# A change to a kernel

A Trainium2 kernel in Tile. Each change is traced through the code before it is run; then its result is given, and at the end why.

## The inputs

From the reference program:

~~~python
D_MODEL = 1024
BATCH = 1
SEQ = 512
DEPTH = 1
DEC_BATCH = 1
DEC_SEQ = 512
PAST_LEN = 128
MIX_WIDTH = D_MODEL
RET_WIDTH = MIX_WIDTH // 2
SSM_WIDTH = MIX_WIDTH - RET_WIDTH
RET_HEADS = 4
RET_HEAD_DIM = RET_WIDTH // RET_HEADS
RET_CHUNK = 128
ROPE_BASE = 10000.0
SSM_GROUP = 16
SSM_GROUPS = SSM_WIDTH // SSM_GROUP
SSM_STATE = 64
DT_MIN = 1e-3
DT_MAX = 1e-1
D_FF = 2816
CONV_WIDTH = 3
EPS = 1e-6
IN_WIDTH = 4 * RET_WIDTH + SSM_WIDTH
kernel_name = "hybrid_retention_s5_encoder"
_drawn_inputs = setup_inputs
def setup_inputs(seed: int = 0) -> dict:
    key = jax.random.key(seed)
    ks = jax.random.split(key, 24)
    f32 = jnp.float32
    nrm = lambda k, s, sc: jax.random.normal(k, s, f32) * sc
    n_idx = jnp.arange(SSM_STATE, dtype=f32)
    sdir = (DEPTH, 2, SSM_GROUPS)
    return {
        "x_prompt": jax.random.normal(ks[0], (BATCH, SEQ, D_MODEL), f32),
        "x_sample": jax.random.normal(ks[1], (DEC_BATCH, DEC_SEQ, D_MODEL), f32),
        "norm_mix": 1.0 + nrm(ks[2], (DEPTH, D_MODEL), 0.02),
        "w_in": nrm(ks[3], (DEPTH, D_MODEL, IN_WIDTH), D_MODEL ** -0.5),
        "ret_gn_gain": 1.0 + nrm(ks[4], (DEPTH, RET_WIDTH), 0.02),
        "s5_lambda_re": -0.5 + nrm(ks[5], sdir + (SSM_STATE,), 0.01),
        "s5_lambda_im": math.pi * n_idx + nrm(ks[6], sdir + (SSM_STATE,), 0.01),
        "s5_log_dt": jax.random.uniform(ks[7], sdir, f32, math.log(DT_MIN), math.log(DT_MAX)),
        "s5_B_re": nrm(ks[8], sdir + (SSM_STATE, SSM_GROUP), (2 * SSM_GROUP) ** -0.5),
        "s5_B_im": nrm(ks[9], sdir + (SSM_STATE, SSM_GROUP), (2 * SSM_GROUP) ** -0.5),
        "s5_C_re": nrm(ks[10], sdir + (SSM_GROUP, SSM_STATE), SSM_STATE ** -0.5),
        "s5_C_im": nrm(ks[11], sdir + (SSM_GROUP, SSM_STATE), SSM_STATE ** -0.5),
        "s5_D": nrm(ks[12], (DEPTH, SSM_WIDTH), 1.0),
        "s5_glu_w": nrm(ks[13], (DEPTH, SSM_WIDTH, SSM_WIDTH), SSM_WIDTH ** -0.5),
        "s5_glu_b": nrm(ks[14], (DEPTH, SSM_WIDTH), 0.01),
        "w_out": nrm(ks[15], (DEPTH, MIX_WIDTH, D_MODEL), MIX_WIDTH ** -0.5),
        "norm_ffn": 1.0 + nrm(ks[16], (DEPTH, D_MODEL), 0.02),
        "w_up": nrm(ks[17], (DEPTH, D_MODEL, 2 * D_FF), D_MODEL ** -0.5),
        "conv_w": nrm(ks[18], (DEPTH, CONV_WIDTH, 2 * D_FF), CONV_WIDTH ** -0.5),
        "conv_b": nrm(ks[19], (DEPTH, 2 * D_FF), 0.01),
        "w_down": nrm(ks[20], (DEPTH, D_FF, D_MODEL), D_FF ** -0.5),
        "norm_final": 1.0 + nrm(ks[21], (D_MODEL,), 0.02),
    }
def setup_inputs(seed=0):
    import zlib
    import numpy as np
    out = dict(_drawn_inputs(seed))
    spreads = {}
    factors = {'norm_mix': 2.988,
     'ret_gn_gain': 6.801,
     's5_lambda_re': 200.0,
     's5_C_im': 110.152,
     's5_glu_b': 189.086,
     'norm_ffn': 10.848,
     'conv_b': 21.665,
     'norm_final': 20.689,
     's5_lambda_im': 39.32,
     's5_log_dt': 40.664,
     's5_B_re': 55.352,
     's5_B_im': 52.728,
     's5_C_re': 64.0}
    for name, (base, spread) in spreads.items():
        noise = np.random.default_rng([zlib.crc32(name.encode()), seed]).standard_normal(out[name].shape)
        drawn = base * np.exp(spread * noise) if base else spread * noise
        out[name] = __import__('jax').numpy.asarray(drawn.astype(out[name].dtype))
    for name, factor in factors.items():
        out[name] = (out[name] * factor).astype(out[name].dtype)
    return out
~~~

## The kernel

This version passes the check below. Parts that the changes do not touch are left out, as marked.

~~~python
import math
from contextlib import ExitStack
import numpy as np
import concourse.bass as bass
import concourse.tile as tile
from concourse import mybir
from concourse._compat import with_exitstack
F32 = mybir.dt.float32
F32R = mybir.dt.float32r
I32 = mybir.dt.int32
AF = mybir.ActivationFunctionType
ALU = mybir.AluOpType
PSUM = bass.MemoryType.PSUM
DRAM = bass.MemoryType.DRAM
P = 128
NK = 8
NT = 1024
NH = 4
NG = 32
NF = 22
# ... lines 21 to 35 left out
def trunk_kernel(ctx: ExitStack, tc: tile.TileContext, xT, w_in, w_out, w_up, w_dn, w_glu, vec, s5p, s5d, cst, gain, outT):
    nc = tc.nc
    V, A, G, T = nc.vector, nc.scalar, nc.gpsimd, nc.tensor
    cp = ctx.enter_context(tc.tile_pool(name="cp", bufs=1))
    wp = ctx.enter_context(tc.tile_pool(name="wp", bufs=2))
# ... lines 41 to 44 left out
    def slot(dt, name):
        return gp.tile([P, NT], dt, tag="g", name=name)
    def bank(tag, name):
        return pp.tile([P, 512], F32, tag="pb", name=name, bufs=8)
    def mm(out, lhsT, rhs, start, stop):
        T.matmul(out, lhsT, rhs, start=start, stop=stop, skip_group_check=True)
    def mm3(out, aH, aL, bH, bL, start, stop):
        mm(out, aH, bH, start, False)
        mm(out, aH, bL, False, False)
        mm(out, aL, bH, False, stop)
    def tt(out, a, b, op, eng=None):
        (eng or V).tensor_tensor(out=out, in0=a, in1=b, op=op)
    def ts(out, a, s1, op0, s2=None, op1=None):
# ... lines 58 to 61 left out
    def stt(out, a, s, b, op0, op1):
        V.scalar_tensor_tensor(out=out, in0=a, scalar=s, in1=b, op0=op0, op1=op1)
    def act(out, a, func=AF.Copy, **kw):
        A.activation(out=out, in_=a, func=func, **kw)
    def hs(h, n=P):
        return slice(h * n, (h + 1) * n)
    def wsplit(raw, name, low=None, alloc=None):
        wH = alloc(F32R, f"{name}_H") if alloc else wp.tile([P, NT], F32R, tag="wH", name=f"{name}_H")
        wL = alloc(F32R, f"{name}_L") if alloc else wp.tile([P, NT], F32R, tag="wL", name=f"{name}_L")
        act(wH, raw)
        tt(wL, raw, wH[:, :].bitcast(F32), ALU.subtract, low or G)
        return wH, wL
    def wload(src, name):
        raw = wp.tile([P, NT], F32, tag="raw", name=f"{name}_r")
        nc.sync.dma_start(out=raw, in_=src)
        return raw
    def wchunk(src, name, low=None, alloc=None):
        return wsplit(wload(src, name), name, low, alloc)
    def rsqrt(dst, src, scale, tmp=None, v=None, t=None):
# ... lines 81 to 85 left out
        for _ in range(3):
# ... lines 87 to 91 left out
    ones = cp.tile([P, P], F32, name="ones")
# ... lines 93 to 96 left out
    gmix, gffn, gfin = vecs[:, 0:8], vecs[:, 8:16], vecs[:, 16:24]
    glub = vecs[:, 24:28]
    cw = vecs[:, 28:28 + 132].rearrange("p (j f) -> p j f", j=3)
    cb = vecs[:, 160:204]
# ... lines 101 to 109 left out
    s1 = s5.enter_context(tc.tile_pool(name="s1", bufs=1))
    early = ExitStack()
    pq = early.enter_context(tc.tile_pool(name="pq", bufs=1))
# ... lines 113 to 115 left out
    def load_x(kf):
        raw = pq.tile([P, NT], F32, tag="xraw", name=f"x{kf}_r", bufs=4)
        nc.sync.dma_start(out=raw, in_=xT[kf])
        xraw[kf] = raw
    def split_x(kf):
        raw = xraw[kf]
        h, lo_ = slot(F32R, f"x{kf}_H"), slot(F32R, f"x{kf}_L")
        act(h, raw, scale=gmix[:, kf:kf + 1])
# ... lines 124 to 126 left out
    def square_x(kf):
        raw = xraw.pop(kf)
        if kf == 0:
            act(sqs, raw, AF.Square)
        else:
            sq = pq.tile([P, NT], F32, tag="sq", name=f"sq{kf}", bufs=2)
# ... lines 133 to 143 left out
        elif (j, part) not in wi:
            wi[j, part] = wchunk(w_in[2 * j + part], f"wi{j}_{part}", V if j == 0 else None)
    def project(j, kind, evac, hook=None, mid=None):
        banks = []
        for kf in range(NK):
# ... lines 149 to 155 left out
            wH, wL = wi[j, kf // 4]
# ... lines 157 to 174 left out
    def evac_u(hh):
        def f(i, ps):
            if i == 0:
                u_all.extend(slot(F32, f"u_all{2 * hh + n}") for n in range(2))
            if i % 2 or hh == 0:
                for n in range(2):
                    act(u_all[2 * hh + n][:, :].rearrange("p (g i c) -> p g i c", g=8, i=8)[:, :, 7 - i, :],
                        ps[:, hs(n)].rearrange("p (g c) -> p g c", g=8), scale=rr[:, i:i + 1])
            else:
                for n in range(2):
                    ts(u_all[2 * hh + n][:, :].rearrange("p (g i c) -> p g i c", g=8, i=8)[:, :, 7 - i, :],
                       ps[:, hs(n)].rearrange("p (g c) -> p g c", g=8), rr[:, i:i + 1], ALU.mult)
        return f
    def spill(dst, t, b, hh):
        for m in range(2):
            nc.sync.dma_start(out=dst[b // 2 - 1 + m, :, :, hs(hh, 256)],
                              in_=t[:, hs(m, 512)].rearrange("p (b f) -> p b f", b=2))
    def evac_v(hh):
        stage = [None]
        def f(b, ps):
            if b % 4 == 0:
                stage[0] = slot(F32, f"vst{hh}{b}")
            act(stage[0][:, hs(b % 4, 256)], ps, scale=rr[:, 8 + b:9 + b])
# ... lines 198 to 200 left out
    def evac_g(hh):
        stage = [None, None]
        def f(b, ps):
            if b % 4 == 0:
                stage[0], stage[1] = slot(F32, f"gst{hh}{b}"), slot(F32, f"gth{hh}{b}")
            t, th_ = stage[0][:, hs(b % 4, 256)], stage[1][:, hs(b % 4, 256)]
            act(th_, ps, AF.Tanh, scale=hr[:, b:b + 1])
            stt(t, ps, hr[:, b:b + 1], gains[:, hs(hh, 256)], ALU.mult, ALU.mult)
            stt(t, th_, 1.0, t, ALU.add, ALU.mult)
# ... lines 210 to 214 left out
    def evac_rot(kind, hh):
        def f(b, ps):
            rp, trigr = rpool
            if (kind, b) not in rot:
                rot[kind, b] = rp.tile([P, 512], F32, tag="rot", name=f"rot_{kind}{b}", bufs=17)
            t1 = rp.tile([P, 256], F32, tag="rt1", name=f"rt1_{kind}{b}{hh}", bufs=2)
            t2 = rp.tile([P, 256], F32, tag="rt2", name=f"rt2_{kind}{b}{hh}", bufs=2)
            swp = with_free(ps, 64, [[128, 2], [-64, 2], [1, 64]])
            cc = with_free(trigr[:, b, 0:64], 0, [[0, 4], [1, 64]])
            ss = with_free(trigr[:, b, 64:192], 0, [[0, 2], [64, 2], [1, 64]])
            tt(t1[:, :].rearrange("p (h d) -> p h d", h=4), ps.rearrange("p (h d) -> p h d", h=4), cc, ALU.mult)
            tt(t2[:, :].rearrange("p (h x d) -> p h x d", h=2, x=2), swp, ss, ALU.mult)
            tt(rot[kind, b][:, hs(hh, 256)], t1[:, :], t2[:, :], ALU.add, G)
        return f
    NS = 2 * NG
# ... lines 230 to 233 left out
    def s5_params():
# ... lines 235 to 237 left out
        def load_bc():
            for j, n in enumerate(("b_re", "b_im", "c_re", "c_im")):
                bst.append(slot(F32, n))
                nc.sync.dma_start(out=bst[j], in_=s5p[:, 3 * NS + j * NT:3 * NS + (j + 1) * NT])
        def sm(name):
            return pq.tile([P, NS], F32, tag=name, name=name)
        def horner(out, x, coefs):
            ts(out, x, coefs[0], ALU.mult)
            yield
            for c in coefs[1:]:
                stt(out, out, c, x, ALU.add, ALU.mult)
                yield
        def nearest(out, x, m):
            ts(out, x, m, ALU.mult)
            yield
            ts(out, out, RND, ALU.add)
            yield
            ts(out, out, RND, ALU.subtract)
            yield
        def exp_parts(x, hi_, kf, r, e):
# ... lines 258 to 260 left out
            stt(r, kf, -LN2_HI, x, ALU.mult, ALU.add)
            yield
            stt(r, kf, -LN2_LO, r, ALU.mult, ALU.add)
            yield
            yield from horner(e, r, [1.0 / 5040, 1.0 / 720, 1.0 / 120, 1.0 / 24, 1.0 / 6, 0.5, 1.0])
        def pow2(p, k):
            ts(p, k, 127.0, ALU.add, 8388608.0, ALU.mult)
            return p[:, :].bitcast(F32)
        def both(*gens):
            gens = list(gens)
            while gens:
                for g in list(gens):
                    try:
                        next(g)
# ... lines 275 to 286 left out
        stt(dt, e, 1.0, q, ALU.add, ALU.mult)
        yield
        xr, th = sm("xr"), sm("th")
        mag, em1, k1, k2 = sm("mag"), sm("em1"), sm("k1"), sm("k2")
        h2, sn, cs_ = sm("h2"), sm("sn"), sm("cs")
        s2, ct, st = sm("s2"), sm("ct"), sm("st")
        den, cr, ci, t0 = sm("den"), sm("cr"), sm("ci"), sm("t0")
        tt(xr, lre, dt, ALU.mult)
        stt(th, lim, 0.5, dt, ALU.mult, ALU.mult)
        yield
        def magnitude():
            yield from exp_parts(xr, 0.0, kf, r, e)
# ... lines 299 to 302 left out
            ts(k2, q3, 1.0, ALU.subtract)
            yield
            tt(mag, em1, q3, ALU.add)
            yield
            tt(em1, em1, k2, ALU.add)
            yield
        def angle():
            yield from nearest(k1, th, INV_PI)
            for c in (PI_1, PI_2, PI_3):
                stt(th, k1, -c, th, ALU.mult, ALU.add)
# ... lines 313 to 319 left out
            stt(sn, sn, 1.0, th, ALU.add, ALU.mult)
            yield
            ts(cs_, cs_, 1.0, ALU.add)
            yield
            stt(s2, sn, 2.0, sn, ALU.mult, ALU.mult)
            yield
            stt(st, sn, 2.0, cs_, ALU.mult, ALU.mult)
            yield
            ts(ct, s2, -1.0, ALU.mult, 1.0, ALU.add)
            yield
        def denominator():
# ... lines 331 to 334 left out
            tt(den, den, t0, ALU.add)
            yield
            V.reciprocal(out=den, in_=den)
# ... lines 338 to 345 left out
        V.memset(PR[:, 0, :], 1.0)
        V.memset(PI[:, 0, :], 0.0)
# ... lines 348 to 351 left out
        tt(nr, nr, s2, ALU.subtract)
        ni = PI[:, 1, :]
        def coefficients():
# ... lines 355 to 360 left out
            tt(cr, cr, t0, ALU.add)
# ... lines 362 to 366 left out
            tt(ci, ci, k1, ALU.subtract)
# ... lines 368 to 370 left out
        def doubling():
            for n in (1, 2, 4):
# ... lines 373 to 383 left out
                tt(orr, orr, tq[:, :n, :], ALU.subtract)
                yield
                tt(oi, oi, tq2[:, :n, :], ALU.add)
                yield
        yield from both(coefficients(), doubling())
        Vp = s1.tile([P, NS, NJ], F32, name="Vp")
        Wp = s1.tile([P, NS, NJ], F32, name="Wp")
        for d in range(2):
            gs = slice(d * NG, (d + 1) * NG)
            def src(x, rows):
# ... lines 394 to 397 left out
            act(Vp[lo, gs, :], src(PR, lo))
            act(Vp[hi, gs, :], src(PI, hi))
            act(Wp[lo, gs, :], src(PI, lo), scale=-1.0)
            act(Wp[hi, gs, :], src(PR, hi))
        a8r = s1.tile([P, NS, 2], F32, name="a8r")
        a8i = s1.tile([P, NS, 2], F32, name="a8i")
        for s in range(2):
            act(a8r[:, :, s], PR[:, 8, :])
            act(a8i[lo, :, s], PI[lo, 8, :])
            act(a8i[hi, :, s], PI[hi, 8, :], scale=-1.0)
        b_re, b_im, c_re, c_im = bst
        bbr, bbi = slot(F32, "bbr"), slot(F32, "bbi")
# ... lines 410 to 412 left out
        tt(as3(bbi), crb, as3(b_im), ALU.mult, G)
        tt(as3(bbr), crb, as3(b_re), ALU.mult)
        tt(as3(b_im), cib, as3(b_im), ALU.mult)
        tt(as3(b_re), cib, as3(b_re), ALU.mult, G)
        tt(bbr, bbr, b_im, ALU.subtract)
        tt(bbi, bbi, b_re, ALU.add)
        for t in (c_re, c_im):
            act(t[hi], t[hi], scale=-1.0)
        s5t.update(Vp=Vp, Wp=Wp, a8r=a8r, a8i=a8i, bbr=bbr, bbi=bbi, c_re=c_re, c_im=c_im)
    def s5_main():
        Vp, Wp, bbr, bbi, c_re, c_im = (s5t[n] for n in ("Vp", "Wp", "bbr", "bbi", "c_re", "c_im"))
        sp = s5.enter_context(tc.tile_pool(name="sp", bufs=1))
        bcat = sp.tile([P, NT + 16], F32, name="bcat")
        G.memset(bcat[:, NT:], 0.0)
        act(bcat[lo, 0:NT], bbr[lo])
        act(bcat[hi, 0:NT], bbi[hi])
# ... lines 429 to 432 left out
        G.memset(Xv[:, 0, :, :, 0], 0.0)
        G.memset(Xv[:, 1, :, :, 63], 0.0)
        def powers(coef_a, coef_b, gd0, j0, nj, name, eng):
            out = sp.tile([P, 4, nj, 16], F32, tag=f"pw{nj}", name=name, bufs=4)
            tmp = sp.tile([P, 4, nj, 16], F32, tag=f"pt{nj}", name=name + "t", bufs=1)
# ... lines 438 to 442 left out
            tt(o, o, t, ALU.add, eng)
            return out
        U = []
        def u_transposes():
            for n in range(8):
                if n % 2 == 0:
                    U.append(slot(F32, f"U{n // 2}"))
                ps = bank("ps", f"pu{n}")
                for j in range(4):
                    T.transpose(ps[:, hs(j)], u_all[n // 2][:, (n % 2) * 512 + j * P:(n % 2) * 512 + (j + 1) * P], ident)
                act(U[n // 2][:, hs(n % 2, 512)], ps)
# ... lines 454 to 456 left out
        def s_pieces():
            pcs = [(d, n) for n in range(8) for d in range(2)]
            bp, ls = {}, {}
            def tr(k):
                d, n = pcs[k]
                pt = bank("ps", f"pbt{d}{n}")
                for j in range(4):
                    T.transpose(pt[:, hs(j)], bp[k][:, j, :, :].rearrange("p a b -> p (a b)"), ident)
                ls[k] = sp.tile([P, 512], F32, tag="ls", name=f"ls{d}{n}", bufs=2)
                act(ls[k], pt)
            def sm_(k):
                d, n = pcs[k]
                px = bank("ps", f"px{d}{n}")
                for j in range(4):
                    mm(px[:, hs(j)], ls[k][:, hs(j)], Ug(4 * n + j), j == 0, True)
                act(Xv[:, d, 4 * n:4 * n + 4, :, (1 - d):(64 - d)],
                    px[:, :].rearrange("p (g s k) -> p g s k", g=4, s=2)[:, :, :, d:63 + d])
            for k in range(len(pcs) + 3):
                if k < len(pcs):
                    d, n = pcs[k]
                    bp[k] = powers(bbr, bbi, d * NG + 4 * n, d, 8, f"bp{d}{n}", V)
# ... lines 478 to 482 left out
        def scan():
# ... lines 484 to 488 left out
            for s in range(1, 63):
                t1 = sp.tile([P, 2, NS], F32, tag="t1", name=f"t1_{s}", bufs=2)
                t2 = sp.tile([P, 2, NS], F32, tag="t2", name=f"t2_{s}", bufs=2)
                tt(t1, ar, xs(full, s, 63 - s), ALU.mult)
                tt(t2[lo], ai[hi], xs(hi, s, 63 - s), ALU.mult)
                tt(t2[hi], ai[lo], xs(lo, s, 63 - s), ALU.mult)
                tt(t1, t1, xs(full, s + 1, 62 - s), ALU.add)
                tt(xs(full, s + 1, 62 - s), t1, t2, ALU.add)
                yield
        def taps():
            for b in range(4):
                cpw = {}
                for n in range(2):
                    for d in range(2):
                        c_ = powers(c_re, c_im, d * NG + 8 * b + 4 * n, 0, NJ, f"cz{d}{b}{n}", G)
# ... lines 504 to 507 left out
                    if n == 0:
                        pz = bank("ps", f"pz{b}")
                    for j in range(4):
                        g = 8 * b + 4 * n + j
                        q_, x_ = (g % 8) // 2, g % 2
                        rows = slice(32 * q_, 32 * q_ + 32)
                        mm(pz[rows, x_ * 240:x_ * 240 + 128], bcat[:, 512 + g * 16:512 + g * 16 + 32],
                           cpw[n, 1][:, j, 1:9, :].rearrange("p a b -> p (a b)"), x_ == 0, False)
                        mm(pz[rows, x_ * 240 + 112:x_ * 240 + 240], bcat[:, g * 16:g * 16 + 32],
                           cpw[n, 0][:, j, 0:8, :].rearrange("p a b -> p (a b)"), False, True)
                Z = sp.tile([P, 480], F32, tag="z", name=f"Z{b}", bufs=1)
                act(Z, pz[:, 0:480])
                zt = Z[:, :].rearrange("p (x w c) -> p x w c", x=2, w=15)[:, :, 7, :]
                tt(zt, zt, Dd[:, b * 32:(b + 1) * 32].rearrange("p (x c) -> p x c", x=2), ALU.add, G)
# ... lines 522 to 525 left out
        def y_load(n):
            toep = slot(F32, f"toep{n}")
# ... lines 528 to 531 left out
            for d in range(2):
                t = slot(F32, f"cy{d}{n}")
                nc.sync.dma_start(out=t[:, :].rearrange("p (g w) -> p g w", g=8), in_=c_sp[d, n])
                cl.append(t)
            s5t["y", n] = toep, cl
        def y_out():
            prev = None
            def transposes(n, ysb):
                yt = slot(F32, f"yT{n}")
                for m in range(2):
                    pt = bank("ps", f"pyt{n}{m}")
                    for j in range(4):
                        T.transpose(pt[:, hs(j)], ysb[:, hs(4 * m + j)], ident)
                    V.tensor_copy(out=yt[:, :].rearrange("p (s i) -> p i s", i=8)[:, 4 * m:4 * m + 4, :],
                                  in_=pt[:, :].rearrange("p (i s) -> p i s", i=4))
                yT.append(yt)
            for n in range(4):
                toep, cl = s5t.pop(("y", n))
                if n < 3:
                    y_load(n + 1)
                ysb = slot(F32, f"ysb{n}")
                for m in range(2):
                    py = bank("ps", f"py{n}{m}")
                    for j in range(4):
                        g = 8 * n + 4 * m + j
                        out = py[:, hs(j)]
                        mm(out, Ug(g), toep[:, hs(4 * m + j)], j == 0, False)
                        for d in range(2):
                            mm(out, Xv[:, d, g, :, :].rearrange("p s k -> p (s k)"), cl[d][:, hs(4 * m + j)], False, d == 1)
                    act(ysb[:, :].rearrange("p (i g c) -> p g i c", g=8, i=8)[:, 4 * m:4 * m + 4],
                        py[:, :].rearrange("p (g i c) -> p g i c", g=4, i=8), AF.Gelu_apprx_tanh)
                    yield
                if prev:
                    transposes(*prev)
                prev = (n, ysb)
            yield
            transposes(*prev)
        return u_transposes, s_pieces, scan, taps, y_load, y_out
    clock = [0.0]
    def main_stream():
        def first(kf):
# ... lines 573 to 580 left out
        warm = bank("ps", "warm")
        for _ in range(T_WARM):
            mm(warm[:, 0:P], ones, ones, True, True)
        raw0 = wp.tile([P, NT], F32, tag="raw", name="wi0_0_r")
        nc.sync.dma_start(out=raw0[:, 0:256], in_=w_in[0, :, 0:256])
        load_x(0)
        nc.sync.dma_start(out=raw0[:, 256:NT], in_=w_in[0, :, 256:NT])
        for kf in range(1, 4):
            load_x(kf)
        w0 = [wp.tile([P, NT], F32R, tag="w" + n, name="wi0_0_" + n) for n in "HL"]
        def first_w(c):
            act(w0[0][:, c], raw0[:, c])
            tt(w0[1][:, c], raw0[:, c], w0[0][:, c].bitcast(F32), ALU.subtract)
        first_w(slice(0, 256))
        split_x(0)
        first_w(slice(256, NT))
        wi[0, 0] = w0
        g0_ = project(0, "u", evac_u(0), hook=first)
        for kf in range(NK):
            yield next(g0_)
        def token_scale():
            pr = bank("ps", "pr")
            for i in range(8):
                mm(pr[:, i:i + 1], x_block(sqs, "u", i), ones[:, 0:1], i == 0, True)
                mm(pr[:, 8 + i:9 + i], x_block(sqs, "c", i), ones[:, 0:1], False, True)
            rsqrt(rr[:, :], pr[:, 0:16], 1.0 / NT, cp)
# ... lines 607 to 609 left out
        yield next(g1_)
        yield from g0_
        u_done.append(0)
        yield from g1_
        u_done.append(1)
# ... lines 615 to 618 left out
        yield from project(6, "c", lambda b, ps: pend.append((b, ps)))
    pend = []
    def s5_stream():
# ... lines 622 to 625 left out
        for _ in s5_params():
# ... lines 627 to 632 left out
        streams.append((max(t, clock[0]), taps_stream(taps)))
        k = 0
        for half, t0 in ((0, T_U0), (1, T_U1)):
# ... lines 636 to 639 left out
            for _ in range(4):
                next(gens)
# ... lines 642 to 644 left out
            while k < (11 if half == 0 else 19):
                next(sps)
# ... lines 647 to 651 left out
        for _ in scan():
# ... lines 653 to 659 left out
        for _ in y_out():
# ... lines 661 to 664 left out
    def taps_stream(taps):
        t = clock[0]
        for _ in taps():
            t += T_TC
            yield t
        taps_done.append(1)
# ... lines 671 to 673 left out
    while more or streams:
        if more:
            cost = next(todo, None)
# ... lines 677 to 680 left out
        while True:
# ... lines 682 to 684 left out
            it = min(due, key=lambda x: x[0])
            streams.remove(it)
            nt = next(it[1], None)
            if nt is not None:
                streams.append((nt, it[1]))
    s5.close()
    ret = ExitStack()
    rp = ret.enter_context(tc.tile_pool(name="rp", bufs=1))
    trig = slot(F32, "trig")
# ... lines 694 to 698 left out
    xi = slot(F32, "xi")
# ... lines 700 to 707 left out
    def rtile(tag, bufs, name, dt=F32):
        return rp.tile([P, 512], dt, tag=tag, name=name, bufs=bufs)
    ev = evac_rot("k", 0)
    for b, ps in pend:
        ev(b, ps)
    vch, Rst = {}, {}
    def load_v(s):
        for c2 in range(2):
            vt = slot(F32, f"vt{s}{c2}")
            nc.sync.dma_start(out=vt, in_=v_sp[2 * s + c2].rearrange("p b f -> p (b f)"))
            vch[s, 2 * c2], vch[s, 2 * c2 + 1] = vt[:, 0:512], vt[:, 512:1024]
    def kv_states(s):
        if True:
            Rs = [slot(F32, f"R{s}{n}") for n in range(3)]
            prev = {}
            for n in range(3):
                for tag, zc, order in (("f", 0, [0, 1, 2, 3]), ("b", 4, [3, 2, 1, 0])):
                    c = order[n]
                    kz = rtile("kz", 2, f"kz{tag}{s}{c}")
                    tt(hview(kz[:, :]), hview(rot["k", 4 * s + c][:, :]), bh(zt_[:, zc:zc + 4]), ALU.mult, G)
                    if n:
                        dec = rtile("misc", 2, f"dec{tag}{s}{c}")
                        tt(hview(dec[:, :]), hview(prev[tag]), bh(zt_[:, 8:12]), ALU.mult, G)
                    yield
                    pk = bank("ps", f"pk{tag}{s}{c}")
                    for h in range(NH):
                        mm(pk[:, hs(h)], kz[:, hs(h)], vch[s, c][:, hs(h)], h == 0, True)
                    st_ = Rs[n][:, hs(zc // 4, 512)]
                    if n == 0:
                        act(st_, pk)
                    else:
                        tt(st_, dec[:, :], pk[:, :], ALU.add)
                    prev[tag] = st_
                    Rst[s, tag, order[n + 1]] = st_
        yield
    def run(*gens):
# ... lines 744 to 750 stand in the diff
            h_, l_ = slot(F32R, f"y{n}_H"), slot(F32R, f"y{n}_L")
            act(h_, yT[n])
            tt(l_, yT[n][:, :], h_[:, :].bitcast(F32), ALU.subtract, G if n % 2 else V)
            yH.append(h_)
            yL.append(l_)
    def glu(o):
        if o == 0:
            wg[1] = wchunk(w_glu[1], "wg1")
        if o == 2:
# ... lines 760 to 767 stand in the diff
                ws = slice(oo * 512 + kb * P, oo * 512 + (kb + 1) * P)
                mm3(pg, wH[:, ws], wL[:, ws], yH[kb][:, fs], yL[kb][:, fs], kb == 0, kb == 3)
# ... lines 770 to 778 stand in the diff
    kvs = kv_states(0)
    for kf, _ in enumerate(project(9, "c", evac_rot("q", 1))):
        next(kvs, None)
        if 3 <= kf < 7:
            glu_split(kf - 3)
    run(kvs)
    rt = {}
    def stage_a(b):
        qk_t = [rtile("rot", 17, f"{kind}T{b}") for kind in "qk"]
        for j, kind in enumerate("qk"):
            pt = bank("pm", f"ptr{kind}{b}")
            for h in range(NH):
                T.transpose(pt[:, hs(h)], rot[kind, b][:, hs(h)], ident)
            act(qk_t[j], pt)
        c = b % 4
        qf = qb = None
        if c > 0:
            qf = rtile("qf", 2, f"qf{b}")
            tt(qf[:, :], qk_t[0][:, :], xi[:, 0:512], ALU.mult, G)
# ... lines 798 to 800 left out
        rt[b] = qk_t, qf, qb
    def stage_b(b):
        qk_t, qf, qb = rt[b]
        pst = bank("ps", f"pst{b}")
        for h in range(NH):
            mm(pst[:, hs(h)], qk_t[1][:, hs(h)], qk_t[0][:, hs(h)], h == 0, True)
        st = rtile("st", 2, f"st{b}")
        tt(st[:, :], pst[:, :], dmask[:, :], ALU.mult)
        rt[b] = st, qf, qb
    osb, ssq, rsq, gts = {}, {}, {}, {}
    def stage_c(b):
        s, c = divmod(b, 4)
        st, qf, qb = rt.pop(b)
        if b % 2 == 0:
            ssq[b // 2] = rp.tile([P, 8], F32, tag="ss", name=f"ss{b}", bufs=2)
# ... lines 816 to 818 left out
        po = bank("ps", f"po{b}")
        for h in range(NH):
            mm(po[:, hs(h)], st[:, hs(h)], vch[s, c][:, hs(h)], h == 0, False)
            if qf is not None:
                mm(po[:, hs(h)], qf[:, hs(h)], Rst[s, "f", c][:, hs(h)], False, qb is None)
            if qb is not None:
                mm(po[:, hs(h)], qb[:, hs(h)], Rst[s, "b", c][:, hs(h)], False, True)
        oc = osb[b]
        V.tensor_copy(out=oc, in_=po)
        junk = rtile("misc", 2, f"junk{b}")
        for h in range(NH):
            act(junk[:, hs(h)], po[:, hs(h)], AF.Square, accum_out=ssq[b // 2][:, 4 * (b % 2) + h:4 * (b % 2) + h + 1])
    def stage_d(s):
        rsq[s] = rp.tile([P, 8], F32, tag="rs", name=f"rs{s}", bufs=2)
        rsqrt(rsq[s][:, :], ssq[s][:, :], 1.0 / P, rp)
    def stage_e(b):
        s, c = divmod(b, 4)
        oc = osb[b]
        gt = gts[b]
        if b % 2:
            for h in range(NH):
                act(oc[:, hs(h)], oc[:, hs(h)], scale=rsq[b // 2][:, 4 * (b % 2) + h:4 * (b % 2) + h + 1])
            tt(oc, oc[:, :], gt[:, :], ALU.mult, G)
            return
        for h in range(NH):
            stt(oc[:, hs(h)], oc[:, hs(h)], rsq[b // 2][:, 4 * (b % 2) + h:4 * (b % 2) + h + 1], gt[:, hs(h)], ALU.mult, ALU.mult)
    def stage_f(b):
        oc = osb[b]
        pt = bank("pm", f"prt{b}")
# ... lines 848 to 869 stand in the diff
        if 0 <= step - 1 < 8:
            stage_b(step - 1)
        next(kvs, None)
        if step > 1:
            stage_c(step - 2)
            next(kvs, None)
        if step in (3, 5, 7):
            stage_d(step // 2 - 1)
            stage_e(step - 3)
            stage_e(step - 2)
        if step in (5, 6, 7, 8):
            stage_f(step - 5)
    wo[1] = wchunk(w_out[1], "wo1")
    stage_c(7)
# ... lines 884 to 1015 stand in the diff
            aH, aL = acts[fb]
            mm3(pd, wH[:, hs(o)], wL[:, hs(o)], aH[:, cs], aL[:, cs], start and fb == fbs[0], stop and fb == fbs[-1])
    def final(q):
        qs = hs(q, 256)
        sq3 = slot(F32, f"sq3{q}")
        for o in range(8):
            sq = sq3[:, 0:256] if o == 0 else sq3[:, 768:NT] if o == 7 else sq3[:, hs(1 + o % 2, 256)]
            act(sq, acc[o][:, qs], AF.Square)
            if 0 < o < 7:
                tt(sq3[:, 0:256], sq3[:, 0:256], sq, ALU.add, G)
            yield
        yield
        pr = bank("ps", f"pr3{q}")
        for i in range(2):
            mm(pr[:, i:i + 1], sq3[:, hs(i)], ones[:, 0:1], i == 0, False)
        for i in range(2):
            mm(pr[:, i:i + 1], sq3[:, hs(6 + i)], ones[:, 0:1], False, True)
        rt_ = cp.tile([P, 2], F32, tag="rt3", name=f"rt3{q}", bufs=2)
        rsqrt(rt_[:, :], pr[:, 0:2], 1.0 / NT, cp)
        rb = []
        for i in range(2):
            rb.append(cp.tile([P, P], F32, tag="rb", name=f"rb3{q}{i}", bufs=4))
            ts(rb[i], ones, rt_[:, i:i + 1], ALU.mult)
        for o in range(8):
            act(acc[o][:, qs], acc[o][:, qs], scale=gfin[:, o:o + 1])
            if o % 4 == 3:
                yield
        pb = bank("ps", f"pb3{q}")
        for i in range(2):
            mm(pb[:, hs(i)], rb[i], ident, i == 0, True)
        R3 = sq3[:, 256:512]
        act(R3, pb[:, 0:256])
        for o in range(8):
            if o in (2, 4, 7):
                tt(acc[o][:, qs], acc[o][:, qs], R3, ALU.mult, G)
            else:
                tt(acc[o][:, qs], pb[:, 0:256], acc[o][:, qs], ALU.mult)
            nc.sync.dma_start(out=outT[o, :, qs], in_=acc[o][:, qs])
            if o % 4 == 3:
                yield
# ... lines 1056 to 1065 stand in the diff
    for q in (2, 3):
# ... lines 1067 to 1073 stand in the diff
                next(g_, None)
# ... lines 1075 to 1080 stand in the diff
T_U1 = 48.0
T_SP = 2.0
T_SC = 1.37
# ... lines 1084 to 1090 stand in the diff
    n = np.arange(P)
    c = np.zeros((P, 2444), f)
    c[:, 0:128] = np.eye(P, dtype=f)
    inv = (f(10000.0) ** (-np.arange(64, dtype=f) / f(64))).astype(f)
    t = (np.arange(4)[None, :] * P + n[:, None]).astype(f)
    ang = t[:, :, None] * inv[None, None, :]
    sn = np.sin(ang)
    c[:, 128:896] = np.concatenate([np.cos(ang), -sn, sn], -1).reshape(P, 768)
    lg = np.log1p(-2.0 ** (-5.0 - np.arange(NH)))
    sc = 128.0 ** -0.5
    diff = np.abs(n[:, None] - n[None, :])
    c[:, 896:1408] = (np.exp(lg[None, :, None] * diff[:, None, :]) * sc).reshape(P, 512)
    c[:, 1408:1920] = np.exp(lg[:, None] * (n + 1.0)[None, :]).reshape(1, 512)
    c[:, 1920:2432] = np.exp(lg[:, None] * (128.0 - n)[None, :]).reshape(1, 512)
    c[:, 2432:2436] = np.exp(lg[None, :] * (127.0 - n)[:, None]) * sc
# ... lines 1106 to 1108 left out
def _arrange(a):
    c = np.ascontiguousarray
    x = np.concatenate([a["x_prompt"], a["x_sample"]], 0)
    x = x.reshape(NT, NK, P).transpose(1, 2, 0)
# ... lines 1113 to 1115 left out
    w_in = w[order].reshape(20, P, NT)
    def tiles(m, nb):
        return m.reshape(-1, P, nb, P).transpose(2, 1, 0, 3).reshape(nb, P, -1)
    w_glu = tiles(a["s5_glu_w"][0], 4).reshape(2, 2, P, 512).transpose(0, 2, 1, 3).reshape(2, P, NT)
# ... lines 1120 to 1128 left out
    ldt = np.broadcast_to(a["s5_log_dt"][0].reshape(1, 64), (P, 64))
    bb = [dup(a[n][0].transpose(2, 0, 1, 3).reshape(64, NT)) for n in ("s5_B_re", "s5_B_im")]
    cc = [dup(a[n][0].transpose(3, 0, 1, 2).reshape(64, NT)) for n in ("s5_C_re", "s5_C_im")]
    s5p = np.concatenate([lam(a["s5_lambda_re"]), lam(a["s5_lambda_im"]), ldt] + bb + cc, 1)
    s5d = np.zeros((4, 32, 4, 2, 16), np.float32)
    d = a["s5_D"][0].reshape(4, 4, 2, 16)
    for k in range(16):
        s5d[:, k, :, :, k] = d[:, :, :, k].transpose(1, 0, 2)
    return {
        "xT": c(x), "w_in": c(w_in), "w_out": c(tiles(a["w_out"][0], 8)), "w_up": c(tiles(a["w_up"][0], 44)),
        "w_dn": c(a["w_down"][0].reshape(NF, P, NT)), "w_glu": c(w_glu), "vec": c(vec), "s5p": c(s5p),
        "s5d": c(s5d.reshape(P, 128)), "cst": _consts(),
        "gain": c(np.broadcast_to(a["ret_gn_gain"][0][None, :], (P, 512))),
    }
def kernel(**inputs):
# ... lines 1144 to 1150 stand in the diff
    with tile.TileContext(nc, schedule_with_timeline_sim=True) as tc:
        trunk_kernel(tc, *args)
    r = _run(nc, [{f"in_{n}": v for n, v in arrays.items()}], core_ids=[0])
    y = r.results[0]["out_T"].reshape(NT, 2, 512).transpose(1, 2, 0)
    return np.ascontiguousarray(y[0:1]), np.ascontiguousarray(y[1:2])
~~~

## The check

Each version is built for the chip and then run in the instruction-level simulator with its race detector on. The run must end, and the outputs must be finite and agree with the reference within bounds. A version can fail by a data race, a semaphore race, a deadlock, NaN or inf, wrong values, a read of memory that it has not written, or a refusal by the build. The simulator fills memory that was never written with NaN and refuses most reads of bytes that still belong to an earlier tile. Tile gives a tile its slot at its first write; tiles of one tag take their slots in the order in which the code first writes them, while other ready work may be reordered; a deadlock over slots is found when the kernel is built. The race detector takes semaphore waits and drains, with what follows from them, as order. Queue order serves between TensorE's matmuls and transposes, except in the row-tile case below; on another engine it does not order a compute instruction's write after an earlier compute instruction's read, whatever the distance. It also counts as data races, when nothing orders them, two engines on one PSUM bank and 32-partition quadrant, reads included; two matmuls from different row tiles of one tiling mode into one bank and quadrant; and two Pool instructions in which different Q7 cores both read or both write the same 16 partitions, the cores being counted from each operand's start partition. A wait on an engine's compute instruction covers its earlier compute instructions. Most reads of SBUF or PSUM bytes last written under another tensor's name are refused, padding included.

## Change 1, to the kernel above

~~~diff
--- before.py
+++ after.py
@@ -744,7 +744,10 @@
         for g in gens:
             for _ in g:
                 pass
-    catH, catL = [None] * 8, [None] * 8
+    cat = {}
+    def cat_hl(kb, s):
+        t = cat[kb, s]
+        return t[:, 0:512], t[:, 512:NT]
     yH, yL = [], []
     def glu_split(n):
         if True:
@@ -760,8 +763,9 @@
             wo[0] = wchunk(w_out[0], "wo0")
         wH, wL = wg[o // 2]
         oo = o % 2
-        catH[4 + o], catL[4 + o] = slot(F32R, f"cat{4 + o}_H"), slot(F32R, f"cat{4 + o}_L")
         for hf in range(2):
+            cat[4 + o, hf] = slot(F32R, f"cat{4 + o}{hf}")
+            cH, cL = cat_hl(4 + o, hf)
             fs = hs(hf, 512)
             pg = bank("pm", f"pg{o}{hf}")
             for kb in range(4):
@@ -770,9 +774,9 @@
             th_ = rtile("misc", 2, f"glt{o}{hf}")
             act(th_, pg, AF.Tanh, scale=0.5, bias=hglub[:, o:o + 1])
             stt(th_, th_, 1.0, yT[o][:, fs], ALU.add, ALU.mult)
-            act(catH[4 + o][:, fs], th_, scale=0.5)
-            stt(catL[4 + o][:, fs], th_, 0.5, catH[4 + o][:, fs].bitcast(F32), ALU.mult, ALU.subtract)
-    wo, pwo = {}, {}
+            act(cH, th_, scale=0.5)
+            stt(cL, th_, 0.5, cH.bitcast(F32), ALU.mult, ALU.subtract)
+    wo = {}
     run(project(7, "c", evac_rot("k", 1)))
     load_v(0)
     run(project(8, "c", evac_rot("q", 0)))
@@ -848,22 +852,23 @@
         for h in range(NH):
             T.transpose(pt[:, hs(h)], oc[:, hs(h)], ident)
         for h in range(NH):
-            act(catH[h][:, hs(b)], pt[:, hs(h)])
-            tt(catL[h][:, hs(b)], pt[:, hs(h)], catH[h][:, hs(b)].bitcast(F32), ALU.subtract)
+            cH, cL = (x[:, hs(b % 4)] for x in cat_hl(h, b // 4))
+            act(cH, pt[:, hs(h)])
+            tt(cL, pt[:, hs(h)], cH.bitcast(F32), ALU.subtract)
     for o in range(4):
         glu(o)
     for h in range(NH):
-        catH[h], catL[h] = slot(F32R, f"cat{h}_H"), slot(F32R, f"cat{h}_L")
+        for s in range(2):
+            cat[h, s] = slot(F32R, f"cat{h}{s}")
     load_v(1)
     kvs = kv_states(1)
-    def out_mm(o, kbs):
+    pwo = {}
+    def out_mm(o, s, kbs=(4, 5, 6, 7, 0, 1, 2, 3)):
         wH, wL = wo[o]
-        for hf in range(2):
-            fs = hs(hf, 512)
-            if (o, hf) not in pwo:
-                pwo[o, hf] = bank("pm", f"pw{o}{hf}")
-            for kb in kbs:
-                mm3(pwo[o, hf], wH[:, hs(kb)], wL[:, hs(kb)], catH[kb][:, fs], catL[kb][:, fs], kb == 4, kb == 3)
+        if (o, s) not in pwo:
+            pwo[o, s] = bank("pm", f"pw{o}{s}")
+        for kb in kbs:
+            mm3(pwo[o, s], wH[:, hs(kb)], wL[:, hs(kb)], *cat_hl(kb, s), kb == 4, kb == 3)
     for step in range(9):
         if step < 8:
             stage_a(step)
@@ -884,132 +889,223 @@
     stage_d(3)
     stage_e(6)
     stage_e(7)
-    out_mm(0, range(4, 8))
+    out_mm(0, 0)
     stage_f(4)
     stage_f(5)
-    out_mm(1, range(4, 8))
+    out_mm(1, 0)
     stage_f(6)
     stage_f(7)
     ret.close()
     g2 = ctx.enter_context(tc.tile_pool(name="g2", bufs=G2SLOTS))
     def slot2(dt, name):
         return g2.tile([P, NT], dt, tag="g2", name=name)
-    acc, x2H, x2L = [], [], []
-    def token_rsqrt(sq, name, hf):
-        pr = bank("ps", f"pr{name}{hf}")
-        for i in range(4):
-            mm(pr[:, i:i + 1], sq[:, hs(4 * hf + i)], ones[:, 0:1], i == 0, True)
-        rt_ = cp.tile([P, 4], F32, tag="rt", name=f"rt{name}{hf}", bufs=2)
+    acc = [slot(F32, f"acc{o}") for o in range(8)]
+    halves = [hs(0, 512), hs(1, 512)]
+    def token_rsqrt(parts, name):
+        pr = bank("ps", f"pr{name}")
+        for n, sq in enumerate(parts):
+            for i in range(4):
+                mm(pr[:, i:i + 1], sq[:, hs(i)], ones[:, 0:1], n + i == 0, n == len(parts) - 1)
+        rt_ = cp.tile([P, 4], F32, tag="rt", name=f"rt{name}", bufs=2)
         rsqrt(rt_[:, :], pr[:, 0:4], 1.0 / NT, cp)
         rb = []
         for i in range(4):
-            rb.append(cp.tile([P, P], F32, tag="rb", name=f"rb{name}{hf}{i}", bufs=4))
+            rb.append(cp.tile([P, P], F32, tag="rb", name=f"rb{name}{i}", bufs=4))
             ts(rb[i], ones, rt_[:, i:i + 1], ALU.mult)
         yield
-        pb = bank("ps", f"pb{name}{hf}")
+        pb = bank("ps", f"pb{name}")
         for i in range(4):
             mm(pb[:, hs(i)], rb[i], ident, i == 0, True)
         yield pb
-    upw = {}
-    sq2 = slot(F32, "sq2")
+    sqt = {}
+    def out_block(o, s):
+        fs = halves[s]
+        xr_ = slot(F32, f"xr{o}{s}")[:, 0:512]
+        nc.sync.dma_start(out=xr_, in_=xT[o][:, fs])
+        out_mm(o, s)
+        tt(acc[o][:, fs], pwo.pop((o, s))[:, :], xr_, ALU.add)
+        first, last = (0, 7) if s == 0 else (2, 1)
+        if o == first:
+            sqt[s] = slot(F32, f"sqt{s}")
+            act(sqt[s][:, 0:512], acc[o][:, fs], AF.Square)
+        else:
+            sq = sqt[s][:, 512:NT]
+            act(sq, acc[o][:, fs], AF.Square)
+            if o != last:
+                tt(sqt[s][:, 0:512], sqt[s][:, 0:512], sq, ALU.add, G)
+    def norm_parts(s):
+        return token_rsqrt([sqt[s][:, 0:512], sqt[s][:, 512:NT]], f"2{s}")
+    def halved(t):
+        return t[:, 0:512], t[:, 512:NT]
+    def hl(dst, src, low=None):
+        h_, l_ = halved(dst)
+        act(h_, src)
+        tt(l_, src, h_.bitcast(F32), ALU.subtract, low or G)
+    tl = []
+    def xtile(name):
+        tl.append(name)
+        return (slot2 if len(tl) <= G2SLOTS else slot)(F32R, name)
+    TM = {}
+    def normal(dst, kb, s, pb):
+        stt(dst, acc[kb][:, halves[s]], gffn[:, kb:kb + 1], pb[:, :], ALU.mult, ALU.mult)
+    ups = [(f, k) for f in range(NF) for k in (0, 1, 2, 3, 4, 5, 6)]
+    ORDER = ("11", "T2", "21", "T3", "T1", "T4", "22")
+    upr, upc, ups_ = {}, {}, {}
+    def up_raw(f, i):
+        if f < NF and (f, i) not in upr:
+            upr[f, i] = wload(w_up[f + NF * i], f"wu{f}{i}")
+    ncomb = [0]
+    def up_comb(f, k):
+        if f >= NF or (f, k) in upc:
+            return
+        up_raw(f, 0)
+        a11, a12 = halved(upr[f, 0])
+        if k == 0:
+            src = a11
+        elif k == 2:
+            src = a12
+        else:
+            up_raw(f, 1)
+            a21, a22 = halved(upr[f, 1])
+            if f not in ups_:
+                ups_[f] = slot(F32, f"us{f}")
+                s1, s2 = halved(ups_[f])
+                tt(s1, a21, a22, ALU.add, G)
+                tt(s2, s1, a11, ALU.subtract, G)
+            s1, s2 = halved(ups_[f])
+            if k == 3:
+                tt(a21, a11, a21, ALU.subtract, G)
+            if k == 6:
+                tt(s2, a12, s2, ALU.subtract, G)
+            src = {1: s2, 3: a21, 4: s1, 5: a22, 6: s2}[k]
+        ncomb[0] += 1
+        t = wp.tile([P, NT], F32R, tag="wH" if ncomb[0] % 2 else "wL", name=f"uc{f}{k}")
+        hl(t, src)
+        upc[f, k] = t
+    def product(f, k, out, start, stop):
+        wH, wL = halved(upc.pop((f, k)))
+        for i in range(4):
+            mm3(out, wH[:, hs(i)], wL[:, hs(i)], *halved(TM[ORDER[k], i]), start and i == 0, stop and i == 3)
+    val, gate, pbank = {}, {}, {}
+    def up_mm(f, k):
+        if k == 0:
+            val[f] = slot(F32, f"val{f}")
+        v0, v1 = halved(val[f])
+        if k == 1:
+            gate[f] = slot(F32, f"gate{f}")
+        if k > 0 and f in gate:
+            g0, g1 = halved(gate[f])
+        if k in (0, 1, 3, 4):
+            pbank[f, k] = bank("pm", f"pz{f}{k}")
+        home = {2: 0, 5: 3, 6: 4}.get(k, k)
+        b = pbank[f, home]
+        product(f, k, b, home == k, True)
+        if k == 0:
+            act(v1, b)
+        elif k == 1:
+            tt(v1, v1, b[:, :], ALU.add)
+        elif k == 2:
+            act(v0, b)
+        elif k == 3:
+            tt(g1, v1, b[:, :], ALU.add)
+        elif k == 4:
+            tt(g1, g1, b[:, :], ALU.add)
+        elif k == 5:
+            tt(g0, v1, b[:, :], ALU.add)
+        else:
+            tt(v1, v1, b[:, :], ALU.add)
+        if home != k or k == 1:
+            del pbank[f, home]
+    seq0 = None
+    for o in range(2, 8):
+        wo[o] = wchunk(w_out[o], f"wo{o}", V if o == 2 else None, slot2)
     for o in range(8):
-        xr_ = wload(xT[o], f"xr{o}")
-        if o == 7:
-            upw[0] = wchunk(w_up[0], "wu0")
-        if 0 < o < 7:
-            wo[o + 1] = wchunk(w_out[o + 1], f"wo{o + 1}", V if o == 1 else None)
-        out_mm(o, range(4) if o < 2 else [4, 5, 6, 7, 0, 1, 2, 3])
-        acc.append(slot(F32, f"acc{o}"))
-        alloc = slot2 if o < G2SLOTS // 2 else slot
-        h_, l_ = alloc(F32R, f"x2_{o}_H"), alloc(F32R, f"x2_{o}_L")
-        x2H.append(h_)
-        x2L.append(l_)
-        for hf in range(2):
-            fs = hs(hf, 512)
-            tt(acc[o][:, fs], pwo[o, hf][:, :], xr_[:, fs], ALU.add)
-        act(h_, acc[o], scale=gffn[:, o:o + 1])
-        stt(l_, acc[o], gffn[:, o:o + 1], h_[:, :].bitcast(F32), ALU.mult, ALU.subtract)
-        if o == 0:
-            act(sq2, acc[o], AF.Square)
-        else:
-            sq = slot(F32, f"sqo{o}")
-            act(sq, acc[o], AF.Square)
-            tt(sq2[:, :], sq2[:, :], sq[:, :], ALU.add, G)
-    R2 = slot(F32, "R2")
-    ups = [x for f in range(NF) for x in (f, NF + f)]
-    def up_mm(n):
-        fb = ups[n]
-        wH, wL = upw.pop(n)
-        if n % 4 in (1, 2):
-            down_load(2 * (n // 4) + n % 4 - 1)
-        if n + 1 < len(ups):
-            upw[n + 1] = wchunk(w_up[ups[n + 1]], f"wu{ups[n + 1]}")
-        pz = [bank("pm", f"pz{fb}{hf}") for hf in range(2)]
-        for hf in range(2):
-            fs = hs(hf, 512)
-            for kb in range(8):
-                mm3(pz[hf], wH[:, hs(kb)], wL[:, hs(kb)], x2H[kb][:, fs], x2L[kb][:, fs], kb == 0, kb == 7)
-        return fb, pz
-    def conv(fb, pz):
-        z = slot(F32, f"z{fb}")
-        c = slot(F32, f"c{fb}")
-        for hf in range(2):
-            tt(z[:, hs(hf, 512)], pz[hf][:, :], R2[:, hs(hf, 512)], ALU.mult)
-        act(c, z, AF.Identity, scale=cw[:, 1, fb:fb + 1], bias=cb[:, fb:fb + 1])
-        yield c
-        c2, z2 = (t[:, :].rearrange("p (s t) -> p s t", s=2) for t in (c, z))
-        stt(c2[:, :, 1:], z2[:, :, :-1], cw[:, 0, fb:fb + 1], c2[:, :, 1:], ALU.mult, ALU.add)
-        stt(c2[:, :, :-1], z2[:, :, 1:], cw[:, 2, fb:fb + 1], c2[:, :, :-1], ALU.mult, ALU.add)
-        if fb < NF:
-            cval[fb] = c
-            return
-        yield
-        act(c, c, AF.Gelu_apprx_tanh)
-        yield
-        cv = cval.pop(fb - NF)
-        tt(cv, cv[:, :], c[:, :], ALU.mult)
-        aH, aL = slot(F32R, f"a{fb}_H"), slot(F32R, f"a{fb}_L")
-        act(aH, cv)
-        yield
-        tt(aL, cv[:, :], aH[:, :].bitcast(F32), ALU.subtract)
-        acts[fb - NF] = aH, aL
-    cval = {}
-    acts = {}
-    dnw = {}
-    def down_load(fb):
-        raw = slot(F32, f"wd{fb}_r")
-        nc.sync.dma_start(out=raw, in_=w_dn[fb])
-        dnw[fb] = wsplit(raw, f"wd{fb}", None, slot)
-    def down(j, hf, side=None, after=None):
-        fs = hs(hf, 512)
-        for o in range(8):
-            pd = bank("ps", f"pd{j}{o}{hf}")
-            for n in range(2):
-                wH, wL = dnw[2 * j + n]
-                aH, aL = acts[2 * j + n]
-                mm3(pd, wH[:, hs(o)], wL[:, hs(o)], aH[:, fs], aL[:, fs], n == 0, n == 1)
+        if o < 2:
+            xr_ = None
+        out_block(o, 0)
+    n0 = norm_parts(0)
+    xf = [slot(F32, f"xf{i}") for i in range(4)]
+    for n, o in enumerate((2, 3, 4, 5, 6, 7, 0, 1)):
+        if n == 4:
+            wo[0] = wchunk(w_out[0], "wo0b")
+        if n == 5:
+            wo[1] = wchunk(w_out[1], "wo1b")
+        out_block(o, 1)
+        if n == 0:
+            next(n0)
+        if n == 1:
+            pb = next(n0)
+            for i in range(4):
+                for j in range(2):
+                    x_ = halved(xf[i])[j]
+                    normal(x_, i + 4 * j, 0, pb)
+                    TM[("11", "21")[j], i] = xtile(f"x{j + 1}1{i}")
+                    hl(TM[("11", "21")[j], i], x_)
+        if n == 6:
+            up_raw(0, 0)
+            up_comb(0, 0)
+    n1 = norm_parts(1)
+    next(n1)
+    seq = [(f, k) for f in range(PRE) for k in (0, 2)] + [(f, k) for f in range(PRE) for k in (1, 3, 4, 5, 6)]
+    seq += [(f, k) for f in range(PRE, NF) for k in range(7)]
+    def conv(f):
+        for z, fb in ((gate.pop(f), NF + f), (val.pop(f), f)):
+            c = slot(F32, f"c{fb}")
+            act(c, z, AF.Identity, scale=cw[:, 1, fb:fb + 1], bias=cb[:, fb:fb + 1])
+            c2, z2 = (t[:, :].rearrange("p (s t) -> p s t", s=2) for t in (c, z))
+            stt(c2[:, :, 1:], z2[:, :, :-1], cw[:, 0, fb:fb + 1], c2[:, :, 1:], ALU.mult, ALU.add)
+            stt(c2[:, :, :-1], z2[:, :, 1:], cw[:, 2, fb:fb + 1], c2[:, :, :-1], ALU.mult, ALU.add)
+            if fb >= NF:
+                act(c, c, AF.Gelu_apprx_tanh)
+                cg = c
+        tt(c, c[:, :], cg[:, :], ALU.mult)
+        alloc = slot2 if f >= NF - 2 else slot
+        aH, aL = alloc(F32R, f"a{f}_H"), alloc(F32R, f"a{f}_L")
+        act(aH, c)
+        tt(aL, c[:, :], aH[:, :].bitcast(F32), ALU.subtract)
+        acts[f] = aH, aL
+    acts, dnw = {}, {}
+    def down_load(f):
+        alloc = slot2 if f >= NF - 2 else slot
+        raw = slot(F32, f"wd{f}_r")
+        nc.sync.dma_start(out=raw, in_=w_dn[f])
+        dnw[f] = wsplit(raw, f"wd{f}", None, alloc)
+    def down(f, items):
+        wH, wL = dnw[f]
+        aH, aL = acts[f]
+        for o, s in items:
+            fs = halves[s]
+            pd = bank("ps", f"pd{f}{o}{s}")
+            mm3(pd, wH[:, hs(o)], wL[:, hs(o)], aH[:, fs], aL[:, fs], True, True)
             tt(acc[o][:, fs], pd[:, :], acc[o][:, fs], ALU.add)
-            if after:
-                after(o)
-            if side and o > 0:
-                next(side, None)
-    R2h = [token_rsqrt(sq2, "2", hf) for hf in range(2)]
-    prev = None
-    for n in range(2 * NF):
-        fb, pz = up_mm(n)
+    for n, (f, k) in enumerate(seq):
         if n == 0:
-            for g_ in R2h:
-                next(g_)
-        if n == 1:
-            for hf in range(2):
-                act(R2[:, hs(hf, 512)], next(R2h[hf]))
-        if prev:
-            run(conv(*prev))
-        prev = (fb, pz)
-        if n % 4 == 0 and 0 < n < 2 * NF - 4:
-            for hf in range(2):
-                down(n // 4 - 1, hf)
-    run(conv(*prev))
+            pb = next(n1)
+            for i in range(4):
+                b11, b21 = halved(xf[i])
+                ta, tb = slot(F32, f"ta{i}"), slot(F32, f"tb{i}")
+                b12, b22 = halved(ta)
+                t3, t2 = halved(tb)
+                normal(b12, i, 1, pb)
+                normal(b22, i + 4, 1, pb)
+                tt(t3, b22, b12, ALU.subtract, G)
+                tt(b12, b12, b11, ALU.subtract)
+                tt(t2, b22, b12, ALU.subtract)
+                tt(b21, b21, t2, ALU.subtract, G)
+                for key, src, low in (("T2", t2, V), ("T3", t3, None), ("T1", b12, None), ("T4", b21, None), ("22", b22, None)):
+                    TM[key, i] = xtile(f"{key}_{i}")
+                    hl(TM[key, i], src, low)
+        for m in range(n, min(n + LOOK + 1, len(seq))):
+            up_comb(*seq[m])
+        up_mm(f, k)
+        if k == 6:
+            conv(f)
+            if f < NF - 3:
+                down_load(f)
+        if k >= 3 and f > 0 and f - 1 < NF - 3:
+            down(f - 1, [(o, s) for o in (2 * (k - 3), 2 * (k - 3) + 1) for s in range(2)])
+        if f == NF - 1 and k in (0, 2, 4):
+            down_load(NF - 3 + k // 2)
     def last_mm(pd, o, cs, fbs, start, stop):
         for fb in fbs:
             wH, wL = dnw[fb]
@@ -1056,10 +1152,10 @@
     h0 = hs(0, 512)
     pds = [bank("ps", f"pe{o}") for o in range(8)]
     for o in range(8):
-        last_mm(pds[o], o, h0, (18, 19), True, False)
+        last_mm(pds[o], o, h0, (NF - 3, NF - 2), True, False)
     fin = [final(0), final(1)]
     for o in range(8):
-        last_mm(pds[o], o, h0, (20, 21), False, True)
+        last_mm(pds[o], o, h0, (NF - 1,), False, True)
         tt(acc[o][:, h0], pds[o][:, :], acc[o][:, h0], ALU.add)
         for g_ in fin:
             next(g_, None)
@@ -1067,7 +1163,7 @@
         cur = final(q)
         for o in range(8):
             pd = bank("ps", f"pe{o}{q}")
-            last_mm(pd[:, 0:256], o, hs(q, 256), (18, 19, 20, 21), True, True)
+            last_mm(pd[:, 0:256], o, hs(q, 256), (NF - 3, NF - 2, NF - 1), True, True)
             tt(acc[o][:, hs(q, 256)], pd[:, 0:256], acc[o][:, hs(q, 256)], ALU.add)
             next(cur)
             for g_ in fin:
@@ -1075,6 +1171,8 @@
         fin.append(cur)
     for g_ in fin:
         run(g_)
+PRE = 3
+LOOK = 3
 T_WARM = 14
 T_PAR = 0.33
 T_U0 = 36.0
@@ -1084,7 +1182,7 @@
 T_TC = 5.0
 T_Y = 3.6
 GSLOTS = 26
-G2SLOTS = 16
+G2SLOTS = 22
 VEC_COLS = 204
 def _consts():
     f = np.float32
@@ -1144,7 +1242,7 @@
     import concourse.bacc as _bacc
     from concourse.bass_utils import run_bass_kernel_spmd as _run
     arrays = _arrange({k: np.asarray(v) for k, v in inputs.items()})
-    nc = _bacc.Bacc("TRN2", target_bir_lowering=False, num_devices=1)
+    nc = _bacc.Bacc("TRN2", target_bir_lowering=False, num_devices=1, dynamic_dma_scratch_size=1024)
     args = [nc.dram_tensor(f"in_{n}", v.shape, mybir.dt.from_np(v.dtype), kind="ExternalInput").ap()
             for n, v in arrays.items()]
     args.append(nc.dram_tensor("out_T", (NK, P, NT), F32, kind="ExternalOutput").ap())
~~~

### Trace

1. The diff, in its order.
- Cat tiles: `catH`/`catL` become `cat[kb, s]`, 16 tiles of [P, 1024] F32R in tag `g`, H in columns 0:512 and L in 512:1024.
- `glu` and `stage_f` write through `cat_hl`.
- `out_mm(o, s, kbs)` does one token half, with banks in `pwo`.
- `token_rsqrt(parts, name)` sums two 512-wide parts; `out_block` loads `xr`, adds into `acc`, and squares into `sqt`.
- The up projection becomes seven products per f (`up_raw`, `up_comb`, `product`, `up_mm`), on tags `raw`, `wH`, `wL`, `g`, `g2`, `pb`.
- `seq`, `conv`, `down_load`, `down` and the tail take new indices.
- Constants: `PRE = 3`, `LOOK = 3`, `G2SLOTS = 22`, and a DMA scratch size of 1024.

2. Cat tiles. Does every half get written before it is read? `glu` writes `cat[4 + o, hf]` for o 0..3, hf 0..1. `stage_f(b)` writes columns `hs(b % 4)` of `cat[h, b // 4]`. `stage_f(0..3)` runs at steps 5 to 8, so `cat[h, 0]` is full before `out_mm(0, 0)`. `stage_f(4..7)` all come before the `s == 1` blocks. Every column is covered.

3. `out_mm`. `out_mm(0, 0)` runs before `out_block(0, 0)`, which calls `out_mm(o, s)` again with (0, 0) already in `pwo`. Does it double the sum? The order begins with kb 4, and `kb == 4` is the start flag. The Trainium skill's PSUM page says such a first matmul clears the written bits over its bank and quadrants and overwrites. The second pass therefore rebuilds the same value. It costs time, not correctness.

4. Norm. For s = 0, `first, last = (0, 7)`: block 0 is squared into columns 0:512, blocks 1 to 6 go through 512:1024 and are added in, and block 7 stays in 512:1024. For s = 1 the loop order is 2,3,4,5,6,7,0,1, with first 2 and last 1. In `token_rsqrt`, only `n + i == 0` starts; columns 1 to 3 of part 0 find clear bits and overwrite, and part 1 adds. The sum is complete.

5. Algebra. Let A11, A12 be the value weights' halves and A21, A22 the gate's. `s1` = A21+A22, `s2` = S1−A11, `a21` becomes A11−A21, and later `s2` = A12−S2. On the other side T1 = B12−B11 (in `b12`), T3 = B22−B12 is taken before `b12` changes, T2 = B22−T1, and `b21` = B21−T2, a negated T4.
- k=0 gives v1 = P1. k=1 gives v1 = P1+P6.
- k=2 adds onto bank 0: v0 = P1+P2.
- k=3: g1 = v1+P7. k=4: g1 gains P5.
- k=5 adds onto bank 3: g0 = v1+P7−P4.
- k=6 adds onto bank 4: v1 gains P5+P3.
All four outputs match Winograd's form. `s2` is overwritten for k=6 only after comb k=1 has read it; order (1,3,4,5,6) keeps that.

6. Banks. `home == k` is the start flag, so k = 2, 5, 6 accumulate onto live banks. With PRE = 3, three k=0 banks could be open, but (f,0) and (f,2) are adjacent and close. Within one f at most banks 3 and 4 stay open together. Eight slots suffice.

7. Tags `wH` and `wL`. A comb tile alternates tags, two slots each, so four are available. `range(n, n + LOOK + 1)` holds at most four unconsumed combs, (n..n+3), consumed in `seq` order. This fits.

8. Tag `raw`. `wload` takes `wp.tile([P, NT], F32, tag="raw", ...)`, and `wp` has `bufs=2`. How many raw tiles must be live at once? `up_raw` loads only if `(f, i) not in upr`, and nothing removes an entry, so later combs of f read the same tile.
- `seq` opens (0,0),(0,2),(1,0),(1,2),(2,0),(2,2),(0,1),(0,3),(0,4),(0,5),(0,6),(1,1)...
- raw (0,0) is loaded after block n == 6. Its readers: comb k=0 (a11), k=2 (a12), then `tt(s2, s1, a11, ...)` in comb (0,1), `tt(a21, a11, a21, ...)` in (0,3), and `tt(s2, a12, s2, ...)` in (0,6).
- At n = 0 the lookahead covers (0,0),(0,2),(1,0),(1,2): raw (1,0) is loaded into the second slot. Its readers reach comb (1,6).
- At n = 1 the lookahead adds (2,0): `up_raw(2, 0)` issues a third raw tile.
- Slots are then held by raw (0,0), until comb (0,6), and raw (1,0), until comb (1,6).

9. Can raw (0,0) be released without raw (2,0)? Its last reader, comb (0,6), needs the final `s2`, which needs `s1` = `tt(s1, a21, a22, ...)` from `upr[0, 1]`. That is a fourth raw tile, first requested at comb (0,1), after `up_raw(2, 0)` in the code. Tiles of one tag are first written in code order, so raw (0,1) cannot overtake raw (2,0). Raw (2,0) waits for raw (0,0) or raw (1,0); raw (0,0) waits on comb (0,6); that waits on raw (0,1); raw (0,1) waits behind raw (2,0). Raw (1,0) likewise needs `upr[1, 1]`, later still. The cycle closes.

10. Does an escape exist? The earlier users of the tag, `wo0b` and `wo1b`, are read only by their splits and have drained, so they neither help nor hurt. From f = PRE on, each f takes two raws and finishes its combs before f + 1 loads, so a two-slot tag would serve there; only the PRE prefix asks for three `(f, 0)` tiles kept alive plus one more.

11. Other slots. In `g`, at block 7 of pass s = 0, before its addition: 16 cat + 7 acc + one `sqt` + one `xr` = 25, within `GSLOTS` = 26. The next `xr` waits only for the preceding addition. In `g2`, 12 tiles hold `wo[2..7]` and 8 the first x tiles: 20 of 22. No second cycle shows here.

12. Space. Tags `g` and `g2` take 48 × 4096 = 196608 bytes and `wp` 6 × 4096 = 24576, in all 221184. 224 KiB less a scratch of 1024 is 228352, leaving about 7,000 for `cp`. Some `cp` tiles are in omitted lines, so the total cannot be formed; visible ones (`ones` 512, `rb` 2048, vectors 816) fit.

13. Weighing: arithmetic, banks and norms close. The `raw` tag needs four live tiles in two slots on every schedule, since first writes keep code order. The forecast is a slot deadlock reported when the kernel is built, with space for `cp` as a smaller, unresolved doubt.

Verdict before the run: it deadlocks (chance of passing: 4 in 100).

### Result

The version deadlocked.

~~~text
DeadlockException: Deadlock detected!
Tile wu20_r_5677 (needed by I-5678, InstDMACopy from kernel.py::76) is waiting for a slot of tag 'raw' of pool 'wp' (bufs=2); all of that tag's slots are held by wu00_r_5489, wu10_r_5654.
If the tiles on a line above must be live at the same time, raise bufs= for their tag or give some of them another tag.
  line 1249, in kernel: with tile.TileContext(nc, schedule_with_timeline_sim=True) as tc:
~~~

## Trying a fix

Steps 8 and 9 found it: `wu20_r` is their raw (2,0), and `wu00_r` and `wu10_r` hold both `raw` slots. The repair keeps the `PRE` first-half weights off that two-slot tag; tag `g` has free slots then, so neither space nor `PRE` changes.

~~~diff
--- before.py
+++ after.py
@@ -954,5 +954,9 @@
     def up_raw(f, i):
         if f < NF and (f, i) not in upr:
-            upr[f, i] = wload(w_up[f + NF * i], f"wu{f}{i}")
+            if f < PRE and i == 0:
+                upr[f, i] = slot(F32, f"wu{f}{i}_r")
+                nc.sync.dma_start(out=upr[f, i], in_=w_up[f])
+            else:
+                upr[f, i] = wload(w_up[f + NF * i], f"wu{f}{i}")
     ncomb = [0]
     def up_comb(f, k):
~~~

Tag `raw` then never needs more than two live tiles. In `g` the peak comes at `down_load(1)`: 8 `acc`, 6 x tiles, one early weight, `val2`, `us2`, 4 activation and 4 down-weight tiles, plus `wd1_r`: 26 of 26. In `g2`, `a20_H` waits for x tiles that `f` = 21 releases, which does not need it. Unsettled are the space for `cp` and the rounding of the seven-product form. Chance of passing: 70 in 100.

The patched version passed the check.

The run confirms that the cycle is gone and that tag `g` holds the three early weights within its 26 slots; the patched version was not run on a chip. The patch cures the fault for the check and keeps `PRE = 3` and the order of the products. It gives up free slots of `g`, down to none by the forecast's count at `down_load(1)`. From f = `PRE` on, both weights still use `raw`.

## Why change 1 failed

The deciding rule is the check's: a tile gets its slot at its first write, and tiles of one tag are first written in code order, so a held tile whose last reader needs a later tile of the same tag can close a cycle.

Before the change, `wchunk` passed its raw tile straight to `wsplit`, its only reader, and `xr_` was last read by its own block's additions into `acc`. No holder of `raw` waited for a later one.

On a chip. The build stops while the instructions are being ordered, so no program exists and nothing reaches a chip.

The trace in hindsight. Steps 8 and 9 decided it, and they hold. Step 12 could not total `cp` because lines are left out; the patch changes no pool size, so the pass of the patched version settles that the space fits. The code of steps 3 to 7 is unchanged in the patched version, whose run supports those steps in the simulator, but for one detail of step 6: banks 3 and 4 are not the only pair open together within one f. From f = `PRE` on, bank 0 stays open until k=2, so it is open beside bank 1 at k=1; that is also two banks, and eight slots still suffice. Step 11's count of `g` stops at the end of pass s = 0; the patch adds tiles after it, and the run shows that they fit.

To carry over. When a change caches loaded tiles of a small rotating tag and reorders their uses, list the tiles alive at each new first write, and check whether any holder's last reader needs a tile of that tag requested later.
